# A change to a kernel

A Trainium2 kernel in Tile. Each change is traced through the code before it is run; then its result is given, and at the end why.

## The inputs

From the reference program:

~~~python
D_MODEL = 1024
BATCH = 1
SEQ = 512
DEPTH = 2
D_MIX = D_MODEL
N_MIXERS = 4
G_WIDTH = D_MIX // N_MIXERS
HEAD_DIM = 64
N_GROUP_HEADS = G_WIDTH // HEAD_DIM
D_FF = 2816
RMS_EPS = 1e-6
POOL_WINDOWS = (2, 4, 8, 16)
POOL_CH = G_WIDTH // len(POOL_WINDOWS)
RWKV_HEADS = N_GROUP_HEADS
RWKV_N = HEAD_DIM
RWKV_W_RANK = 64
RWKV_A_RANK = 32
RWKV_G_RANK = 64
RWKV_SIZES = (G_WIDTH, G_WIDTH, G_WIDTH, RWKV_W_RANK, RWKV_A_RANK, RWKV_G_RANK)
RWKV_COLS = sum(RWKV_SIZES)
RWKV_LN_EPS = 64e-5
NSA_HEADS = N_GROUP_HEADS
NSA_CMP_LEN = 32
NSA_CMP_STRIDE = 16
NSA_CMP_HIDDEN = 128
NSA_SEL_BLOCK = 64
NSA_TOP_N = 16
NSA_WINDOW = 512
NSA_QBLK = 64
NSA_FORCE_BONUS = 1e4
NSA_NEG = -1e9
NSA_SIZES = (G_WIDTH,) + (HEAD_DIM,) * 6 + (3 * NSA_HEADS,)
NSA_COLS = sum(NSA_SIZES)
CONV_WIDTH = 3
CONV_COLS = 3 * G_WIDTH
P_SIZES = (G_WIDTH, RWKV_COLS, NSA_COLS, CONV_COLS)
P_TOTAL = sum(P_SIZES)
kernel_name = "hybrid_parallel_heads_block"
~~~

The reference program's inputs, by name, type and shape:

~~~text
x: float32 [1, 512, 1024]
ffn1_norm: float32 [2, 1024]
ffn1_w_gate: float32 [2, 1024, 2816]
ffn1_w_up: float32 [2, 1024, 2816]
ffn1_w_down: float32 [2, 2816, 1024]
mix_norm: float32 [2, 1024]
w_in: float32 [2, 1024, 2604]
pool_w: float32 [2, 4, 64, 64]
pool_scale: float32 [2, 256]
rwkv_mu: float32 [2, 928]
rwkv_w0: float32 [2, 256]
rwkv_w_up: float32 [2, 64, 256]
rwkv_a0: float32 [2, 256]
rwkv_a_up: float32 [2, 32, 256]
rwkv_g_up: float32 [2, 64, 256]
rwkv_k_k: float32 [2, 256]
rwkv_k_a: float32 [2, 256]
rwkv_r_k: float32 [2, 4, 64]
rwkv_ln_w: float32 [2, 256]
rwkv_ln_b: float32 [2, 256]
nsa_q_norm: float32 [2, 64]
nsa_k_norm: float32 [2, 3, 64]
nsa_cmp_pos: float32 [2, 32, 64]
nsa_cmp_k_w1: float32 [2, 2048, 128]
nsa_cmp_k_w2: float32 [2, 128, 64]
nsa_cmp_v_w1: float32 [2, 2048, 128]
nsa_cmp_v_w2: float32 [2, 128, 64]
conv_w: float32 [2, 3, 256]
w_out: float32 [2, 1024, 1024]
ffn2_norm: float32 [2, 1024]
ffn2_w_gate: float32 [2, 1024, 2816]
ffn2_w_up: float32 [2, 1024, 2816]
ffn2_w_down: float32 [2, 2816, 1024]
~~~

## The kernel

This version passes the check below. Parts that the changes do not touch are left out, as marked.

~~~python
import math
from contextlib import ExitStack
import numpy as np
import concourse.bass as bass
import concourse.tile as tile
from concourse import mybir
from concourse._compat import with_exitstack
F32 = mybir.dt.float32
F32R = mybir.dt.float32r
I32 = mybir.dt.int32
AF = mybir.ActivationFunctionType
ALU = mybir.AluOpType
AX = mybir.AxisListType
PSUM = bass.MemoryType.PSUM
P = 128
DEPTH = 2
D = 1024
S = 512
FF = 2816
NF = FF // P
NFH = NF // 2
NCH = D // P
HD = 64
C = 64
NC = S // C
NEG = -1e9
RMS_EPS = 1e-6
LN_EPS = 64e-5
DECAY = math.exp(-0.5)
GELU_A = 0.044715
GELU_B = math.sqrt(2.0 / math.pi)
SHIFTED = ["L0", "L1", "k0", "r0", "v0", "k1", "r1", "v1"]
NAMES = "L0 L1 k0 r0 v0 KV k1 r1 v1 KS q0 q1 VS a0 a1 c0 u0 b0 c1 u1 b1".split()
NT = len(NAMES)
def _layout(entries):
    off, pos = {}, 0
    for name, width in entries:
        off[name] = (pos, width)
        pos += width
    return off, pos
CST, NCST = _layout([
# ... lines 42 to 44 left out
VEC, NVEC = _layout([
# ... lines 46 to 48 left out
MAT, NMAT = _layout([("wg", 256), ("aup", 256), ("pw", 256), ("w2k", 128), ("w2v", 64)])
def _constants():
    c = np.zeros((P, NCST), np.float32)
    def put(name, a):
        o, w = CST[name]
        c[:, o:o + w] = np.asarray(a, np.float32).reshape(P, w)
# ... lines 55 to 81 left out
    put("sl", np.broadcast_to(np.tile(slopes, 4)[None], (P, 16)))
    return c
class Net:
    PRI = (0, 0, 300, 2000, 3000)
    def __init__(self, ctx, tc):
        self.ctx, self.tc, self.nc = ctx, tc, tc.nc
        pool = lambda name, bufs, **kw: ctx.enter_context(tc.tile_pool(name=name, bufs=bufs, **kw))
        self.cst = pool("cst", 1)
        self.vp = pool("vp", 2)
        self.hp = pool("hp", 1)
# ... lines 92 to 95 left out
        self.ps = pool("ps", 1, space=PSUM)
        self.dr = pool("dr", 1, space=bass.MemoryType.DRAM)
        self.n = 0
    def nm(self, s):
        self.n += 1
        return f"{s}_{self.n}"
    def psum(self, tag, bufs):
        return self.ps.tile([P, 512], F32, tag=tag, name=self.nm(tag), bufs=bufs)
    def pd(self):
        return self.psum("d", 2)
    def pr(self):
        return self.psum("r", 2)
    def pn(self):
        return self.psum("n", 2)
    def tmp(self):
        return self.tp.tile([P, 520], F32, tag="t", name=self.nm("t"))
    def small(self, n, tag, dt=F32, bufs=2):
        return self.sm.tile([P, n], dt, tag=tag, name=self.nm(tag), bufs=bufs)
    def constants(self, cst):
        t = self.cst.tile([P, NCST], F32, tag="cst", name="cst")
        self.nc.sync.dma_start(t, cst)
        self.c = {k: t[:, o:o + w] for k, (o, w) in CST.items()}
        self.ident = self.c["ident"]
    def zeros(self):
        zero = self.tmp()
        self.nc.gpsimd.memset(zero, 0.0)
        self.adram = self.dr.tile([P, 1040], F32, tag="a", name="adram")
        self.tdram = self.dr.tile([2, P, 1040], F32, tag="t", name="tdram")
        for k in range(2):
            for q in range(2):
                self.nc.sync.dma_start(self.tdram[k, 64 * q:64 * q + 64].rearrange("b (s w) -> (b s) w", w=520), zero)
    def vectors(self, vec):
        nc = self.nc
        v = self.vp.tile([P, NVEC], F32, tag="vec", name=self.nm("vec"))
        nc.sync.dma_start(v, vec)
        self.v = {k: v[:, o:o + w] for k, (o, w) in VEC.items()}
    def derive(self, mat):
        nc = self.nc
        m = self.vp.tile([P, NMAT], F32, tag="mat", name=self.nm("mat"), bufs=1)
        nc.sync.dma_start(m, mat)
        d = self.vp.tile([P, 24], F32, tag="der", name=self.nm("der"))
        self.m = {k: m[:, o:o + w] for k, (o, w) in MAT.items()}
        self.om = d[:, 0:8]
        nc.vector.tensor_scalar(self.om, self.v["mu"], -1.0, 1.0, ALU.mult, ALU.add)
# ... lines 140 to 158 left out
        for _ in range(3):
# ... lines 160 to 162 left out
    def wload(self, src, n):
        w = self.wst.tile([P, 2048], F32, tag="w", name=self.nm("w"))
        self.nc.sync.dma_start(w[:, :n], src)
        return w
    def split(self, w, n):
        hi = self.wsp.tile([P, 1024], F32R, tag="wh", name=self.nm("wh"))
        lo = self.wsp.tile([P, 1024], F32R, tag="wl", name=self.nm("wl"))
        self.cut(hi[:, :n], lo[:, :n], w)
        return hi, lo
    def cut(self, hi, lo, w):
        self.nc.scalar.copy(hi, w)
        self.nc.vector.tensor_sub(lo, w, hi.bitcast(F32))
    def mm3(self, ps, wh, wl, xh, xl, n, first=True, last=True, order=None):
        for i, k in enumerate(order or range(n)):
            sl = slice(k * P, (k + 1) * P)
            self.nc.tensor.matmul(ps, wh[:, sl], xh[:, k], start=(first and i == 0), stop=False)
            self.nc.tensor.matmul(ps, wh[:, sl], xl[:, k], start=False, stop=False)
            self.nc.tensor.matmul(ps, wl[:, sl], xh[:, k], start=False, stop=(last and i == n - 1))
    def feed(self, c, g, h, square=True):
        nc = self.nc
        x = self.x[:, c]
        nc.scalar.activation(h[0][:, c], x, AF.Copy, scale=g[:, c:c + 1])
        nc.vector.scalar_tensor_tensor(h[1][:, c], x, g[:, c:c + 1], h[0][:, c].bitcast(F32), ALU.mult, ALU.subtract)
        if square:
            self.square(c)
    def square(self, c):
        nc = self.nc
        x = self.x[:, c]
        if c == 0:
            nc.scalar.activation(self.sq, x, AF.Square)
            return
        t = self.tmp()[:, :S]
        nc.scalar.activation(t, x, AF.Square)
        (nc.vector if c % 2 else nc.gpsimd).tensor_add(self.sq, self.sq, t)
    def htiles(self, pool):
        return [pool.tile([P, NCH, S], F32R, tag=t, name=self.nm(t)) for t in ("hh", "hl")]
    def stats(self):
        nc = self.nc
        st = self.psum("c", 1)
        for i in range(4):
            nc.tensor.matmul(st[:, i:i + 1], self.sq[:, i * P:(i + 1) * P], self.c["ones"], start=True, stop=True)
        v = self.small(4, "nv")
        nc.vector.tensor_scalar(v, st[:, 0:4], 1.0 / D, RMS_EPS, ALU.mult, ALU.add)
        y = self.small(4, "ny")
        self.rsqrt(v, y, [P, 4])
        self.inv = y
    def spread(self):
        nc = self.nc
        y = self.inv
        bc = self.psum("o", 1)
        for i in range(4):
            nc.tensor.transpose(bc[:, i * P:(i + 1) * P], y[:, i:i + 1].to_broadcast([P, P]), self.ident)
        self.rs = self.vp.tile([P, S], F32, tag="rs", name=self.nm("rs"), bufs=1)
        nc.scalar.copy(self.rs, bc)
    def gateup(self, wgu, ff):
        if self.pre:
            ws, self.pre = self.pre, None
            return ws
        w = self.wload(wgu[:, ff], 2048)
        return [self.split(w[:, o:o + 1024], 1024) for o in (0, 1024)]
    def act(self, ah, al, pg, pu):
        nc = self.nc
        t = self.tmp()[:, :S]
        nc.vector.tensor_mul(t, pg, self.rs)
        th = self.tmp()[:, :S]
        nc.scalar.activation(th, t, AF.Tanh, scale=0.5)
        nc.vector.scalar_tensor_tensor(th, th, 1.0, t, ALU.add, ALU.mult)
        nc.vector.tensor_mul(th, th, pu)
        nc.scalar.copy(ah, th)
        nc.gpsimd.tensor_sub(al, th, ah.bitcast(F32))
    def ffn(self, h, wgu, wd, g, spill):
        nc = self.nc
        nh = None
        with self.tc.tile_pool(name=self.nm("ap"), bufs=1) as ap:
            for half in range(2):
                ah = ap.tile([P, NFH, S], F32R, tag="ah", name=self.nm("ah"))
                al = ap.tile([P, NFH, S], F32R, tag="al", name=self.nm("al"))
# ... lines 240 to 279 left out
    def mix(self, h, win, wout, cmpk, cmpv, g):
# ... lines 281 to 283 left out
        def tilep(i):
# ... lines 285 to 297 left out
            else:
# ... lines 299 to 302 left out
                self.mp = self.mes.enter_context(self.tc.tile_pool(name=self.nm("mp"), bufs=1))
# ... lines 304 to 309 left out
        hp = self.hes.enter_context(self.tc.tile_pool(name=self.nm("h2"), bufs=1))
# ... lines 311 to 323 left out
    def open_x(self):
        self.xes = ExitStack()
        xp = self.xes.enter_context(self.tc.tile_pool(name=self.nm("xp"), bufs=1))
        self.sq = xp.tile([P, S], F32, tag="sq", name=self.nm("sq"))
        xp.tile([P, 72], F32, tag="gap", name=self.nm("gap"))
        self.x = xp.tile([P, NCH, S], F32, tag="x", name=self.nm("x"))
    def mt(self, name, shape, dt=F32, bufs=None):
        kw = {} if bufs is None else {"bufs": bufs}
        return self.mp.tile(shape, dt, tag=name, name=self.nm(name), **kw)
    def homes(self):
        self.L0 = self.mt("L0", [P, S])
        self.uring()
        for n in ("cblk0", "cblk1", "q0", "q1"):
            self.mt(n, [P, S])
        self.mt("T32", [P, 256], bufs=2)
    def yt(self, c):
        t = self.mt({0: "cblk0", 1: "cblk1", 6: "q0", 7: "q1"}[c], [P, S])
        self.y[c] = t
        return t
    def mixers(self, tilep, cmpk, cmpv):
# ... lines 344 to 348 left out
        PR = self.PRI
        raw = {}
        st = {}
        def at(off, fn, *a):
            save = self.tc.cur_priority
            self.tc.cur_priority = p0 + off
            r = fn(*a)
            self.tc.cur_priority = save
            return r
        def take(i, ps):
            n = NAMES[i]
            if n in SHIFTED:
                sh[n] = self.shift(ps, i)
            else:
                t = self.ring() if n in ("VS", "KV") else self.mt(n, [P, S])
                nc.vector.tensor_mul(t, ps, self.rs)
                raw[n] = t
            if "L0" in sh and "L1" in sh and "rw" not in st:
                st["rw"] = Rwkv(self, sh)
            for j in range(2):
                if all(n in sh for n in ("L0", "L1", f"k{j}", f"r{j}", f"v{j}")) and j not in st:
                    st[j] = 1
                    st["rw"].prep(j)
            if n == "KV":
                st["cmp"] = self.compress(self.cmp_blocks(raw[n]), cmpk, cmpv)
            if all(n in raw for n in ("KV", "q0", "q1", "KS", "VS")) and "L1" in sh and "u" not in st:
                st["u"] = at(PR[1], self.nsa, raw, sh["L1"], st["cmp"]) if PR[1] else self.nsa(raw, sh["L1"], st["cmp"])
        first = [tilep(i) for i in range(2)]
        for i in range(2):
            take(i, first[i])
        for i in range(2, 13):
            take(i, tilep(i))
        rw = st["rw"]
        units = st["u"]
        at(PR[0], rw.solve)
        late = self.conv(1, tilep, 18)
        def filler():
            for j in range(2):
                self.pool(j, tilep(13 + j))
            for piece in self.conv(0, tilep, 15):
                piece()
        at(PR[4], filler)
        def chain(g):
            for _ in rw.chain(g):
                pass
            rw.out(g)
        for k, _ in enumerate(units):
            if k in (1, 3, 5):
                at(PR[4] + 10 * k, late[k // 2])
            if k == 5:
                self.yh = self.hp.tile([P, NCH, S], F32R, tag="hh", name=self.nm("yh"))
                self.yl = self.hp.tile([P, NCH, S], F32R, tag="hl", name=self.nm("yl"))
        at(PR[2], chain, 0)
        at(PR[2] + 200, chain, 1)
        for c in (0, 1, 6, 7, 4, 5):
            at(PR[4] + 100, self.put, c, slice(0, S), self.y[c])
        self.tc.cur_priority = p0 + 10000
    def put(self, c, sl, src):
        self.nc.scalar.copy(self.yh[:, c, sl], src)
        self.nc.vector.tensor_sub(self.yl[:, c, sl], src, self.yh[:, c, sl].bitcast(F32))
    def ring(self):
        return self.mt("s", [P, S], bufs=7)
    def rring(self):
        return self.mt("s", [P, S], F32R, bufs=7)
    def uring(self):
        return self.mt("u", [P, 16 + S], bufs=3)
    def shift(self, ps, i):
        nc = self.nc
        name = NAMES[i]
        mi = SHIFTED.index(name)
        p = self.tmp()[:, :S]
        nc.vector.tensor_mul(p, ps, self.rs)
        m = self.tmp()
        nc.gpsimd.memset(m[:, 0:1], 0.0)
        nc.scalar.activation(m[:, 1:S + 1], p, AF.Copy, scale=self.v["mu"][:, mi:mi + 1])
        if name[0] == "L":
            t = self.L0 if name == "L0" else self.mt(name, [P, S])
        else:
            if name[0] == "v":
                vt = self.mt(name, [P, C + S])
                t = vt[:, C:]
                if name == "v0":
                    self.v0 = vt
                    nc.gpsimd.memset(vt[:, 0:C], 0.0)
            else:
                t = self.mt("kr", [P, S], bufs=4)
        nc.vector.scalar_tensor_tensor(t, p, self.om[:, mi:mi + 1], m[:, 0:S], ALU.mult, ALU.add)
        return t
    def headnorm(self, sqs, eps, psum, tmp):
        nc = self.nc
        rows = 2 * len(sqs)
        pst = psum()
        for k, sq in enumerate(sqs):
            for i in range(4):
                o = rows * i + 2 * k
                nc.tensor.matmul(pst[:, o:o + 2], sq[:, i * P:(i + 1) * P], self.c["bd"][:, 0:P:HD],
                                 start=True, stop=True)
        v = self.small(4 * rows, f"hv{rows}")
        y = self.small(4 * rows, f"hy{rows}")
        if eps is None:
            nc.vector.tensor_scalar(v, pst[:, 0:4 * rows], 1e-24, None, ALU.max)
        else:
            nc.vector.tensor_scalar(v, pst[:, 0:4 * rows], 1.0 / HD, eps, ALU.mult, ALU.add)
        self.rsqrt(v, y, [P, 4 * rows])
        y3 = y.rearrange("p (i r) -> p i r", r=rows)
        for k in range(len(sqs)):
            w = tmp()[:, :S]
            nc.scalar.copy(w.rearrange("p (i a b) -> p i a b", i=4, b=HD),
                           y3[:, :, 2 * k:2 * k + 2].unsqueeze(3).to_broadcast([P, 4, 2, HD]))
            b = psum()
            for i in range(4):
                nc.tensor.transpose(b[:, i * P:(i + 1) * P], w[:, i * P:(i + 1) * P], self.ident)
            yield b
    def nsa(self, raw, L1, cmp):
        nc = self.nc
        v, c = self.v, self.c
        Q = [raw["q0"], raw["q1"]]
        KS, VS = raw["KS"], raw["VS"]
        VT = self.mt("VT", [P, 2, 4, P], F32R)
        pv = self.pn()
        for i in range(4):
            nc.tensor.transpose(pv[:, i * P:(i + 1) * P], VS[:, i * P:(i + 1) * P], self.ident)
        for br in range(2):
            src = pv.rearrange("p (i d) -> p i d", i=4)[:, :, 64 * br:64 * br + 64]
# ... lines 473 to 483 left out
        for br, hs in enumerate(halves):
# ... lines 485 to 495 left out
        pg = self.pn()
# ... lines 497 to 506 left out
        def at(fn, *a):
            nonlocal p1
            save, self.tc.cur_priority = self.tc.cur_priority, p1
            r = fn(*a)
            p1, self.tc.cur_priority = self.tc.cur_priority, save
            return r
# ... lines 513 to 568 left out
        def run():
            yt = self.mt("T16", [P, 2, S])
            self.y[4], self.y[5] = yt[:, 0], yt[:, 1]
            prev = None
            for u in units:
                sc = at(scores, *u)
                if prev is not None:
                    at(values, *prev)
                prev = (sc, *u)
                yield
            at(values, *prev)
# ... lines 580 to 630 left out
        pk = self.pn()
# ... lines 632 to 657 left out
    def compressed(self, Q, kbd, vc, gh):
# ... lines 659 to 666 left out
        E = self.mt("KS", [P, S]).rearrange("p (i h n) -> p i h n", i=4, h=4)
        ef = E.rearrange("p i h n -> p (i h n)")
        e3 = E.rearrange("p i h n -> p (i h) n")
        bc = lambda a: a.unsqueeze(2).to_broadcast([P, 16, 32])
# ... lines 671 to 685 left out
    def conv(self, j, tilep, i):
# ... lines 687 to 689 left out
        def gate():
            pc = tilep(i)
            st["c"] = self.uring()[:, :S]
            nc.vector.tensor_mul(st["c"], pc, self.rs)
            nc.gpsimd.tensor_mul(st["c"], st["c"], self.rs)
        def taps():
            pu = tilep(i + 1)
            z = self.uring()[:, :S + 2]
            nc.gpsimd.memset(z[:, 0:2], 0.0)
            nc.vector.tensor_mul(z[:, 2:], st["c"], pu)
            t = self.yt(6 + j)
            nc.scalar.activation(t, z[:, 0:S], AF.Copy, scale=cw[:, j:j + 1])
            for w in (1, 2):
                nc.vector.scalar_tensor_tensor(t, z[:, w:w + S], cw[:, 2 * w + j:2 * w + j + 1], t, ALU.mult, ALU.add)
            nc.gpsimd.tensor_mul(t, t, self.rs)
        def close():
            pb = tilep(i + 2)
            nc.vector.tensor_mul(self.y[6 + j], self.y[6 + j], pb)
        return [gate, taps, close]
    def pool(self, j, pa):
        nc = self.nc
        u = self.uring()
        nc.gpsimd.memset(u[:, 0:16], 0.0)
        nc.vector.tensor_mul(u[:, 16:], pa, self.rs)
        a = self.uring()
        b = self.uring()
        add = nc.gpsimd.tensor_add
        add(a[:, 1:], u[:, 1:], u[:, :-1])
        nc.gpsimd.memset(a[:, 0:1], 0.0)
        if j == 1:
            nc.gpsimd.memset(b[:, 0:2], 0.0)
            add(b[:, 2:], a[:, 2:], a[:, :-2])
            nc.gpsimd.memset(a[:, 0:4], 0.0)
            add(a[:, 4:], b[:, 4:], b[:, :-4])
        sh = 2 if j == 0 else 8
        nc.gpsimd.tensor_copy(b[0:64, 16:], a[0:64, 16:])
        add(b[64:, 16:], a[64:, 16:], a[64:, 16 - sh:S + 16 - sh])
        tot = b[:, 16:]
        fix = self.c["pfix"][:, j * 16:(j + 1) * 16]
        nc.vector.tensor_mul(a[:, 0:16], tot[:, 0:16], fix)
        nc.vector.scalar_tensor_tensor(tot, tot, self.c["pinv"][:, j:j + 1], u[:, 16:], ALU.mult, ALU.subtract)
        nc.vector.tensor_sub(tot[:, 0:16], a[:, 0:16], u[:, 16:32])
        pp = self.pn()
        nc.tensor.matmul(pp, self.m["pw"][:, j * P:(j + 1) * P], tot, start=True, stop=True)
        nc.scalar.activation(self.yt(j), pp, AF.Copy, scale=self.v["ps"][:, j:j + 1])
class Rwkv:
    def __init__(self, net, sh):
        self.net, self.sh = net, sh
        nc = net.nc
        self.T0 = sh["L0"]
        nc.scalar.activation(self.T0, self.T0, AF.Tanh, scale=net.c["sc"])
        nc.vector.tensor_scalar(self.T0[64:], self.T0[64:], 0.5, 0.5, ALU.mult, ALU.add)
        self.sav = net.mt("sav", [P, NC, 2, 2, HD])
        self.KR, self.AK, self.W, self.bv = [], [], [], []
        self.Hb = []
        for i in range(5):
            h = net.mt(f"H{i}", [P, 2, P])
            nc.gpsimd.memset(h, 0.0)
            self.Hb.append(h)
    def prep(self, j):
        net = self.net
        nc, v, c, sh, sav = net.nc, net.v, net.c, self.sh, self.sav
        js = slice(j * P, (j + 1) * P)
        k, r, vv = sh[f"k{j}"], sh[f"r{j}"], sh[f"v{j}"]
        psw = net.pr()
        nc.tensor.matmul(psw, net.m["wg"][0:64, js], self.T0[0:64], start=True, stop=True)
        lw = net.tmp()[:, :S]
        nc.scalar.activation(lw, psw, AF.Tanh, bias=net.hw0[:, j:j + 1], scale=0.5)
        nc.vector.tensor_scalar(lw, lw, -0.5 * DECAY, -0.5 * DECAY, ALU.mult, ALU.add)
        psa = net.pr()
        nc.tensor.matmul(psa, net.m["aup"][0:32, js], sh["L1"][0:32], start=True, stop=True)
        tha = net.tmp()[:, :S]
        nc.scalar.activation(tha, psa, AF.Tanh, bias=net.ha0[:, j:j + 1], scale=0.5)
        cs = net.tmp()[:, :S]
        nc.vector.tensor_tensor_scan(cs, c["rmask"], lw, 0.0, ALU.mult, ALU.add)
        E = net.tmp()[:, :NC * (C + 1)].rearrange("p (a b) -> p a b", b=C + 1)
        nc.gpsimd.memset(E[:, :, 0:1], 1.0)
        nc.scalar.activation(E[:, :, 1:], cs.rearrange("p (a b) -> p a b", b=C), AF.Exp)
        Em = net.tmp()[:, :S].rearrange("p (a b) -> p a b", b=C)
        nc.scalar.activation(Em, cs.rearrange("p (a b) -> p a b", b=C), AF.Exp, scale=-1.0)
        w = net.mt(f"W{j}", [P, NC])
        nc.gpsimd.tensor_copy(w, E[:, :, C])
        self.W.append(w)
        sq = net.tmp()[:, :S]
        nc.scalar.activation(sq, k, AF.Square, scale=v["kk"][:, j:j + 1])
        rb = next(net.headnorm([sq], None, net.pr, net.tmp))
        kk = net.tmp()[:, :S]
        nc.vector.scalar_tensor_tensor(kk, k, v["kk"][:, j:j + 1], rb, ALU.mult, ALU.mult)
        kr = net.mt(f"KR{j}", [P, NC, 2, C])
        r3 = lambda a: a.rearrange("p (a b) -> p a b", b=C)
        nc.vector.tensor_mul(kr[:, :, 0], r3(kk), E[:, :, 0:C])
        nc.vector.tensor_mul(kr[:, :, 1], r3(r), E[:, :, 1:])
        ak = net.mt(f"AK{j}", [P, NC, 2, C])
        nc.vector.scalar_tensor_tensor(kk, tha, 1.0, kk, ALU.add, ALU.mult)
        nc.vector.scalar_tensor_tensor(ak[:, :, j], r3(kk), -0.5, Em, ALU.mult, ALU.mult)
        nc.vector.tensor_scalar(tha, tha, net.hka[:, j:j + 1], net.oka[:, j:j + 1], ALU.mult, ALU.add)
        nc.vector.tensor_mul(tha, tha, k)
        nc.vector.tensor_mul(ak[:, :, 1 - j], r3(tha), Em)
        nc.vector.scalar_tensor_tensor(tha, tha, v["rk"][:, j:j + 1], r, ALU.mult, ALU.mult)
        for g in range(2):
            pv = net.pr()
            for cc in range(4):
                ch = 4 * g + cc
                if j == 0:
                    nc.tensor.transpose(pv[:, cc * P:(cc + 1) * P], net.v0[:, ch * C:(ch + 2) * C], net.ident)
                else:
                    nc.tensor.transpose(pv[0:64, cc * P:(cc + 1) * P], vv[:, ch * C:(ch + 1) * C], net.ident)
            hs = slice(64 * (1 - j), 64 * (2 - j))
            nc.scalar.copy(sav[hs, 4 * g:4 * g + 4, j].rearrange("p a b d -> p a (b d)"),
                           pv[hs].rearrange("p (a b) -> p a b", b=P))
        pb = net.pr()
        nc.tensor.matmul(pb, c["bd"], tha, start=True, stop=True)
        nc.vector.tensor_mul(vv, vv, pb)
        self.bv.append(vv)
        self.KR.append(kr)
        self.AK.append(ak)
    def chain(self, g):
        net = self.net
        nc, sav, KR, W = net.nc, self.sav, self.KR, self.W
        M, T64 = self.M, self.T64
        for cc in range(4):
            ch = 4 * g + cc
            H = self.Hb[ch % 5]
            pr = net.psum("c", 1)
            for j in range(2):
                a, b = slice(64 * j, 64 * j + 64), slice(64 * (1 - j), 64 * (2 - j))
                if ch > 0:
                    nc.tensor.matmul(pr[a, 0:P], KR[j][:, ch, 0], H[:, j], start=True, stop=False)
                for hp in range(2):
                    o = pr[a, hp * 64:hp * 64 + 64]
                    nc.tensor.matmul(o, M[b, j, hp, ch, 0], sav[b, ch, j, hp], start=(ch == 0),
                                     stop=(ch == 0 or hp == 1))
            R = net.mt("R", [P, P], bufs=2)
            nc.scalar.copy(R, pr[:, :P])
            pa = net.psum("c", 1)
            for j in range(2):
                a = slice(64 * j, 64 * j + 64)
                for hp in range(2):
                    hs = slice(64 * hp, 64 * hp + 64)
                    nc.tensor.matmul(pa[a, hs], T64[a, hp, ch], R[a, hs], start=True, stop=True)
            nc.scalar.copy(sav[0:64, ch, 0].rearrange("p b d -> p (b d)"), pa[0:64, :P])
            nc.vector.tensor_copy(sav[64:, ch, 1].rearrange("p b d -> p (b d)"), pa[64:, :P])
            if ch == NC - 1:
                yield
                return
            phs = net.psum("c", 1)
            for j in range(2):
                for hp in range(2):
                    hs = slice(64 * hp, 64 * hp + 64)
                    nc.tensor.matmul(phs[hs, j * 64:j * 64 + 64],
                                     self.AK[j][:, ch].rearrange("p a b -> p (a b)")[:, hs], sav[:, ch, j, hp],
                                     start=True, stop=True)
            Hn = self.Hb[(ch + 1) % 5]
            for hp in range(2):
                hs = slice(64 * hp, 64 * hp + 64)
                p3 = phs[hs, 0:P].rearrange("p (j v) -> p j v", v=HD)
                if ch == 0:
                    nc.vector.tensor_copy(Hn[hs, :, hs], p3)
                else:
                    for j in range(2):
                        nc.vector.scalar_tensor_tensor(Hn[hs, j, hs], H[hs, j, hs], W[j][hs, ch:ch + 1],
                                                       p3[:, j], ALU.mult, ALU.add)
            yield
    def out(self, g):
        net = self.net
        nc, v, sav, KR = net.nc, net.v, self.sav, self.KR
        M = self.M
        py = []
        for j in range(2):
            p = net.pr()[:, 0:256]
            p4 = p.rearrange("p (c h v) -> p c h v", c=2, h=2)
            for cc in range(4):
                ch = 4 * g + cc
                H = self.Hb[ch % 5]
                par = slice(64 * (ch % 2), 64 * (ch % 2) + 64)
                if ch > 0:
                    nc.tensor.matmul(p4[par, cc // 2].rearrange("p h v -> p (h v)"), KR[j][:, ch, 1], H[:, j],
                                     start=True, stop=False)
                for hp in range(2):
                    nc.tensor.matmul(p4[par, cc // 2, hp], M[:, j, hp, ch, 1], sav[:, ch, j, hp], start=(ch == 0),
                                     stop=(ch == 0 or hp == 1))
            py.append(p)
        y = self.ln(py)
        pt = net.pr()
        for j in range(2):
            for cc in range(2):
                i = 2 * j + cc
                nc.tensor.transpose(pt[:, i * P:(i + 1) * P], y[:, j, cc].rearrange("p h v -> p (h v)"), net.ident)
        ts_ = slice(256 * g, 256 * g + 256)
        t = net.tmp()[:, :S]
        for j in range(2):
            tj = t[:, 256 * j:256 * j + 256]
            nc.scalar.activation(tj, pt[:, 256 * j:256 * j + 256], AF.Identity, bias=v["lnb"][:, j:j + 1],
                                 scale=v["lnw"][:, j:j + 1])
            nc.vector.tensor_add(tj, tj, self.bv[j][:, ts_])
        pg = net.pr()
        for j in range(2):
            nc.tensor.matmul(pg[:, 256 * j:256 * j + 256], net.m["wg"][64:, j * P:(j + 1) * P], self.T0[64:, ts_],
                             start=True, stop=True)
        nc.vector.tensor_mul(t, t, pg)
        for j in range(2):
            net.put(2 + j, ts_, t[:, 256 * j:256 * j + 256])
    def ln(self, py):
        net = self.net
        nc = net.nc
        bc = lambda a: a.unsqueeze(2).to_broadcast([P, 4, HD])
        y = net.tmp()[:, :S].rearrange("p (j c h v) -> p j c h v", j=2, c=2, h=2)
        yf = y.rearrange("p j c h v -> p j (c h) v")
        mu = net.small(8, "lmu")
        for j in range(2):
            nc.vector.tensor_reduce(mu[:, 4 * j:4 * j + 4], py[j].rearrange("p (a v) -> p a v", v=HD), AX.X, ALU.add)
        nc.vector.tensor_scalar(mu, mu, 1.0 / HD, None, ALU.mult)
        for j in range(2):
            nc.vector.tensor_sub(yf[:, j], py[j].rearrange("p (a v) -> p a v", v=HD), bc(mu[:, 4 * j:4 * j + 4]))
        t = net.tmp()[:, :S]
        nc.scalar.activation(t, y.rearrange("p j c h v -> p (j c h v)"), AF.Square)
        var = net.small(8, "lvar")
        nc.vector.tensor_reduce(var, t.rearrange("p (a v) -> p a v", v=HD), AX.X, ALU.add)
        nc.vector.tensor_scalar(var, var, 1.0 / HD, LN_EPS, ALU.mult, ALU.add)
        rs = net.small(8, "lrs")
        net.rsqrt(var, rs, [P, 8])
        ya = y.rearrange("p j c h v -> p (j c h) v")
        nc.vector.tensor_mul(ya, ya, rs.unsqueeze(2).to_broadcast([P, 8, HD]))
        return y
    def solve(self):
        net = self.net
        nc, c, KR, AK, W = net.nc, net.c, self.KR, self.AK, self.W
        dma = nc.sync.dma_start
        M = net.mt("M", [P, 2, 2, NC, 2, C])
        for j in range(2):
            for hp in range(2):
                hs = slice(64 * hp, 64 * hp + 64)
                for g in range(2):
                    pm = net.pr()
                    for i in range(4):
                        ch = 4 * g + i
                        nc.tensor.matmul(pm[:, i * P:(i + 1) * P], AK[j][hs, ch].rearrange("p a b -> p (a b)"),
                                         KR[j][hs, ch].rearrange("p a b -> p (a b)"), start=True, stop=True)
                    nc.vector.tensor_mul(M[:, j, hp, 4 * g:4 * g + 4].rearrange("p c a b -> p c (a b)"),
                                         pm.rearrange("p (i a) -> p i a", i=4),
                                         c["msk"].unsqueeze(1).to_broadcast([P, 4, P]))
        ad, td = net.adram, net.tdram
        av = ad.rearrange("(j b s) w -> j b (s w)", j=2, s=4)[:, :, 0:C * C].rearrange("j b (s t) -> j s b t", t=C)
        for j in range(2):
            dma(av[j], M[64 * j:64 * j + 64, j, :, :, 0].rearrange("s h c t -> s (h c) t"))
        blk = net.mt("T32", [P, 256], bufs=2).rearrange("p (a b) -> p a b", b=16)
        dma(blk, ad[:, 0:1024].rearrange("b (i t) -> b i t", t=C)[:, :, 0:16])
        Tb = net.tmp()[:, :S].rearrange("p (k a b) -> p k a b", k=2, a=16)
        tmp = net.tmp()
        eng = nc.vector
        nc.gpsimd.memset(Tb, 0.0)
        nc.gpsimd.memset(Tb[:, 0].rearrange("p a b -> p (a b)")[:, 0:256:17], 1.0)
        T = Tb[:, 0]
        for s in range(15):
            n = 15 - s
            m = tmp[:, :n * (s + 1)].rearrange("p (a b) -> p a b", b=s + 1)
            eng.tensor_mul(m, blk[:, s, s + 1:16].unsqueeze(2).to_broadcast([P, n, s + 1]),
                           T[:, s, 0:s + 1].unsqueeze(1).to_broadcast([P, n, s + 1]))
            eng.tensor_add(T[:, s + 1:, 0:s + 1], T[:, s + 1:, 0:s + 1], m)
        eng.tensor_copy(Tb[:, 1], T.rearrange("p a b -> p b a"))
        T16 = net.mt("T16", [P, 2, NC, C])
        TT = net.mt("TT", [P, 2, NC, C])
        for k in range(2):
# ... lines 953 to 955 left out
        for k in range(2):
            for j in range(2):
                dma((T16, TT)[k][64 * j:64 * j + 64].rearrange("s h c t -> s (h c) t"), tv[k, j])
        f = lambda t: t.rearrange("p c t -> p (c t)")
        pair = lambda t, n: t.rearrange("p (c t) -> p c t", t=n)
        insts = [(j, cc) for cc in range(NC) for j in range(2)]
        top = lambda j: slice(64 * j, 64 * j + 32)
        bot = lambda j: slice(64 * j + 32, 64 * j + 64)
        NO, U, pt, p2, T32 = {}, {}, {}, {}, {}
        for hp in range(2):
            NO[hp] = pair(net.tmp()[:, :S], C)
            for j in range(2):
                a = slice(64 * j, 64 * j + 64)
                nc.gpsimd.tensor_mul(NO[hp][a], M[a, j, hp, :, 0], c["off1"][a].unsqueeze(1).to_broadcast([64, NC, C]))
            pu = net.pr()
            for j, cc in insts:
                a = slice(64 * j, 64 * j + 64)
                nc.tensor.matmul(pu[a, cc * C:cc * C + C], NO[hp][a, cc], T16[a, hp, cc], start=True, stop=True)
            U[hp] = pair(net.tmp()[:, :S], C)
            nc.scalar.copy(f(U[hp]), pu)
        for hp in range(2):
            p2 = net.pr()
            for j, cc in insts:
                o = cc * 32
                nc.tensor.matmul(p2[top(j), o:o + 32], TT[top(j), hp, cc, 0:32], U[hp][top(j), cc, 0:32], start=True, stop=True)
            T32[hp] = net.mt("T32", [P, 256], bufs=2).rearrange("p (c t) -> p c t", t=32)
            for j in range(2):
                nc.vector.tensor_add(T32[hp][top(j)], pair(p2[top(j), 0:256], 32), T16[top(j), hp, :, 0:32])
            pt = net.pr()
            for j, cc in insts:
                a = slice(64 * j, 64 * j + 64)
                nc.tensor.matmul(pt[a, cc * C:cc * C + C], U[hp][a, cc], TT[a, hp, cc], start=True, stop=True)
            nc.vector.tensor_add(f(TT[:, hp]), f(TT[:, hp]), pt)
        for hp in range(2):
            p3 = net.pr()
            for j, cc in insts:
                o = cc * 32
                nc.tensor.matmul(p3[bot(j), o:o + 32], M[top(j), j, hp, cc, 0, 32:64], T32[hp][top(j), cc],
                                 start=True, stop=True)
            for j in range(2):
                nc.scalar.copy(f(T32[hp][bot(j)]), p3[bot(j), 0:256])
        for hp in range(2):
            p4 = net.pr()
            for j, cc in insts:
                o = cc * 32
                nc.tensor.matmul(p4[top(j), o:o + 32], T32[hp][bot(j), cc], TT[bot(j), hp, cc, 32:64],
                                 start=True, stop=True)
            for j in range(2):
                nc.vector.tensor_copy(TT[top(j), hp, :, 32:64], pair(p4[top(j), 0:256], 32))
        for g in range(2):
            for j in range(2):
                ake = net.tmp()[:, :S].rearrange("p (a b) -> p a b", b=P)
                akv = AK[j][:, 4 * g:4 * g + 4].rearrange("p c a b -> p c (a b)")
                nc.vector.tensor_mul(ake, akv, W[j][:, 4 * g:4 * g + 4].unsqueeze(2).to_broadcast([P, 4, P]))
                pk = net.pr()
                for cc in range(4):
                    nc.tensor.transpose(pk[:, cc * P:(cc + 1) * P], ake[:, cc], net.ident)
                nc.scalar.copy(akv, pk.rearrange("p (c a) -> p c a", c=4))
        self.M, self.T64 = M, TT
@with_exitstack
def tile_hybrid_trunk(ctx, tc, x, cst, vec, mat, win, wout, g1, d1, g2, d2, cmpk, cmpv, out):
    nc = tc.nc
    net = Net(ctx, tc)
    net.open_x()
    net.xd = net.dr.tile([P, NCH, S], F32, tag="xd", name="xd")
    net.out = out
    net.vectors(vec[0])
    w = net.wst.tile([P, 2048], F32, tag="w", name="w_first")
    nc.sync.dma_start(w[:, :1024], g1[0][:, 0, :1024])
    for c in range(NCH):
        nc.sync.dma_start(net.x[:, c], x[c * P:(c + 1) * P])
    nc.sync.dma_start(w[:, 1024:], g1[0][:, 0, 1024:])
    net.constants(cst)
    h = net.htiles(net.hp)
    net.pre = [net.split(w[:, :1024], 1024)]
    for c in range(NCH):
        net.feed(c, net.v["g1"], h, False)
    net.pre.append(net.split(w[:, 1024:], 1024))
    for c in range(NCH):
        net.square(c)
    def late():
        net.derive(mat[0])
        net.zeros()
    net.late = late
    for l in range(DEPTH):
        h = net.ffn(h, g1[l], d1[l], net.v["gm"], True)
        h = net.mix(h, win[l], wout[l], cmpk[l], cmpv[l], net.v["g2"])
        if l + 1 < DEPTH:
            net.vectors(vec[l + 1])
            net.derive(mat[l + 1])
            h = net.ffn(h, g2[l], d2[l], net.v["g1"], False)
            net.hes.close()
        else:
            net.ffn(h, g2[l], d2[l], None, False)
    net.hes.close()
    net.xes.close()
def _arrange(i):
    L = DEPTH
    f = lambda n: np.asarray(i[n])
    def chan(a):
        return a.reshape(L, -1, P).transpose(0, 2, 1)
    W = f("w_in")
    A, B = 0, 256
    N = B + 928
    V = N + 652
# ... lines 1061 to 1071 left out
    for n in NAMES:
        for e in cols[n]:
            parts.append(W[:, :, e[0]:e[0] + e[1]] if isinstance(e, tuple) else e)
    win = np.concatenate(parts, 2).reshape(L, NCH, P, NT, P).transpose(0, 2, 3, 1, 4).reshape(L, P, NT, D)
    wout = f("w_out").reshape(L, NCH, P, NCH, P).transpose(0, 2, 3, 1, 4).reshape(L, P, NCH, D)
    def gu(n):
        a = np.stack([f(f"{n}_w_gate"), f(f"{n}_w_up")], 1)
        return a.reshape(L, 2, NCH, P, NF, P).transpose(0, 3, 4, 1, 2, 5).reshape(L, P, NF, 2 * D)
    def dn(n):
        a = f(f"{n}_w_down").reshape(L, 2, NFH, P, NCH, P)
        return a.transpose(0, 3, 1, 4, 2, 5).reshape(L, P, 2, NCH, NFH * P)
    mu = f("rwkv_mu")
# ... lines 1084 to 1087 left out
    vecs = [chan(f("ffn1_norm")), chan(f("mix_norm")), chan(f("ffn2_norm")), chan(mus), chan(f("rwkv_w0")),
            chan(f("rwkv_a0")), chan(f("rwkv_k_k")), chan(f("rwkv_k_a")), chan(f("rwkv_r_k").reshape(L, 256)),
            chan(f("rwkv_ln_w")), chan(f("rwkv_ln_b")), chan(np.tile(f("nsa_q_norm"), (1, 2))),
            chan(np.concatenate([kn[:, 1], kn[:, 2]], 1)), chan(np.tile(kn[:, 0], (1, 2))),
# ... lines 1092 to 1094 left out
    def put(name, a, r0=0, c0=0):
        o = MAT[name][0] + c0
        mat[:, r0:r0 + a.shape[1], o:o + a.shape[2]] = a
# ... lines 1098 to 1103 left out
    put("w2k", np.tile(f("nsa_cmp_k_w2"), (1, 1, 2)))
# ... lines 1105 to 1111 left out
def kernel(**inputs):
# ... lines 1113 to 1116 left out
    for name, a in _arrange(inputs).items():
        a = np.ascontiguousarray(a)
        arrays[f"in_{name}"] = a
        args.append(nc.dram_tensor(f"in_{name}", a.shape, mybir.dt.from_np(a.dtype), kind="ExternalInput").ap())
    out = nc.dram_tensor("out", (D, S), F32, kind="ExternalOutput").ap()
# ... lines 1122 to 1126 left out
~~~

## The check

Each version is built for the chip and then run in the instruction-level simulator with its race detector on. The run must end, and the outputs must be finite and agree with the reference within bounds. A version can fail by a data race, a semaphore race, a deadlock, NaN or inf, wrong values, a read of memory that it has not written, or a refusal by the build. The simulator fills memory that was never written with NaN and refuses most reads of bytes that still belong to an earlier tile. Tile gives a tile its slot at its first write; tiles of one tag take their slots in the order in which the code first writes them, while other ready work may be reordered; a deadlock over slots is found when the kernel is built.

## Change 1, to the kernel above

~~~diff
--- before.py
+++ after.py
@@ -389,8 +389,7 @@
                 piece()
         at(PR[4], filler)
         def chain(g):
-            for _ in rw.chain(g):
-                pass
+            rw.chain(g)
             rw.out(g)
         for k, _ in enumerate(units):
             if k in (1, 3, 5):
@@ -407,9 +406,9 @@
         self.nc.scalar.copy(self.yh[:, c, sl], src)
         self.nc.vector.tensor_sub(self.yl[:, c, sl], src, self.yh[:, c, sl].bitcast(F32))
     def ring(self):
-        return self.mt("s", [P, S], bufs=7)
+        return self.mt("s", [P, S], bufs=6)
     def rring(self):
-        return self.mt("s", [P, S], F32R, bufs=7)
+        return self.mt("s", [P, S], F32R, bufs=6)
     def uring(self):
         return self.mt("u", [P, 16 + S], bufs=3)
     def shift(self, ps, i):
@@ -741,11 +740,7 @@
         nc.vector.tensor_scalar(self.T0[64:], self.T0[64:], 0.5, 0.5, ALU.mult, ALU.add)
         self.sav = net.mt("sav", [P, NC, 2, 2, HD])
         self.KR, self.AK, self.W, self.bv = [], [], [], []
-        self.Hb = []
-        for i in range(5):
-            h = net.mt(f"H{i}", [P, 2, P])
-            nc.gpsimd.memset(h, 0.0)
-            self.Hb.append(h)
+        self.H = net.mt("H", [P, NC, 2, HD])
     def prep(self, j):
         net = self.net
         nc, v, c, sh, sav = net.nc, net.v, net.c, self.sh, self.sav
@@ -803,53 +798,88 @@
         self.bv.append(vv)
         self.KR.append(kr)
         self.AK.append(ak)
+    def early(self, M):
+        net = self.net
+        nc, sav, KR, AK, W = net.nc, self.sav, self.KR, self.AK, self.W
+        self.KT = net.mt("KT", [P, NC, 2, HD])
+        for g in range(2):
+            pk, pm = net.pr(), net.pr()
+            for j in range(2):
+                a, b = slice(64 * j, 64 * j + 64), slice(64 * (1 - j), 64 * (2 - j))
+                for cc in range(4):
+                    ch = 4 * g + cc
+                    nc.tensor.matmul(pk[a, cc * P:(cc + 1) * P], KR[j][:, ch, 0], net.ident, start=True, stop=True)
+                    for hp in range(2):
+                        o = cc * P + hp * HD
+                        nc.tensor.matmul(pm[a, o:o + HD], M[b, j, hp, ch, 0], sav[b, ch, j, hp], start=True, stop=True)
+            nc.scalar.copy(self.KT[:, 4 * g:4 * g + 4].rearrange("p c h k -> p (c h k)"), pk)
+            self.take(g, pm)
+        for g in range(2):
+            for j in range(2):
+                ake = net.tmp()[:, :S].rearrange("p (a b) -> p a b", b=P)
+                akv = AK[j][:, 4 * g:4 * g + 4].rearrange("p c a b -> p c (a b)")
+                nc.vector.tensor_mul(ake, akv, W[j][:, 4 * g:4 * g + 4].unsqueeze(2).to_broadcast([P, 4, P]))
+                pk = net.pr()
+                for cc in range(4):
+                    nc.tensor.transpose(pk[:, cc * P:(cc + 1) * P], ake[:, cc], net.ident)
+                nc.scalar.copy(akv, pk.rearrange("p (c a) -> p c a", c=4))
+    def take(self, g, ps):
+        nc, sav = self.net.nc, self.sav
+        for j, copy in enumerate((nc.scalar.copy, nc.vector.tensor_copy)):
+            a = slice(64 * j, 64 * j + 64)
+            copy(sav[a, 4 * g:4 * g + 4, j].rearrange("p c h v -> p c (h v)"), ps[a].rearrange("p (c x) -> p c x", c=4))
+    def carry(self):
+        net = self.net
+        nc, sav, KR, AK, M, T64 = net.nc, self.sav, self.KR, self.AK, self.M, self.T64
+        each = lambda g: [(j, cc, hp, 4 * g + cc, slice(64 * j, 64 * j + 64)) for cc in range(4) for j in range(2)
+                          for hp in range(2)]
+        for g in range(2):
+            pg, pu = net.pr(), net.pr()
+            for j, cc, hp, ch, a in each(g):
+                o = cc * P + hp * HD
+                nc.tensor.matmul(pg[a, o:o + HD], T64[a, hp, ch], self.KT[a, ch, hp], start=True, stop=True)
+            for j, cc, hp, ch, a in each(g):
+                o = cc * P + hp * HD
+                nc.tensor.matmul(pu[a, o:o + HD], T64[a, hp, ch], sav[a, ch, j, hp], start=True, stop=True)
+            for j, copy in enumerate((nc.scalar.copy, nc.vector.tensor_copy)):
+                a = slice(64 * j, 64 * j + 64)
+                copy(M[a, j, :, 4 * g:4 * g + 4, 0], pg[a].rearrange("p (c h k) -> p h c k", c=4, h=2))
+            self.take(g, pu)
+        for g in range(2):
+            pp, pk = net.pr(), net.pr()
+            for j, cc, hp, ch, a in each(g):
+                hs, o = slice(64 * hp, 64 * hp + 64), j * 256 + cc * HD
+                nc.tensor.matmul(pp[hs, o:o + HD], M[a, j, hp, ch, 0], AK[j][a, ch].rearrange("p a b -> p (a b)")[:, hs],
+                                 start=True, stop=True)
+            for j, cc, hp, ch, a in each(g):
+                hs, o = slice(64 * hp, 64 * hp + 64), j * 256 + cc * HD
+                nc.tensor.matmul(pk[hs, o:o + HD], M[a, j, hp, ch, 0], M[a, j, hp, ch, 1], start=True, stop=True)
+            for j in range(2):
+                part = lambda p: p[:, 256 * j:256 * j + 256].rearrange("p (c k) -> p c k", c=4)
+                cs = slice(4 * g, 4 * g + 4)
+                nc.scalar.copy(KR[j][:, cs, 0], part(pp))
+                nc.vector.tensor_add(KR[j][:, cs, 1], KR[j][:, cs, 1], part(pk))
     def chain(self, g):
         net = self.net
-        nc, sav, KR, W = net.nc, self.sav, self.KR, self.W
-        M, T64 = self.M, self.T64
-        for cc in range(4):
-            ch = 4 * g + cc
-            H = self.Hb[ch % 5]
-            pr = net.psum("c", 1)
+        nc, sav, KR, AK, W, H = net.nc, self.sav, self.KR, self.AK, self.W, self.H
+        for ch in range(4 * g, min(4 * g + 4, NC - 1)):
+            p = net.psum("c", 1)
             for j in range(2):
-                a, b = slice(64 * j, 64 * j + 64), slice(64 * (1 - j), 64 * (2 - j))
-                if ch > 0:
-                    nc.tensor.matmul(pr[a, 0:P], KR[j][:, ch, 0], H[:, j], start=True, stop=False)
-                for hp in range(2):
-                    o = pr[a, hp * 64:hp * 64 + 64]
-                    nc.tensor.matmul(o, M[b, j, hp, ch, 0], sav[b, ch, j, hp], start=(ch == 0),
-                                     stop=(ch == 0 or hp == 1))
-            R = net.mt("R", [P, P], bufs=2)
-            nc.scalar.copy(R, pr[:, :P])
-            pa = net.psum("c", 1)
-            for j in range(2):
-                a = slice(64 * j, 64 * j + 64)
+                o = slice(j * HD, j * HD + HD)
                 for hp in range(2):
                     hs = slice(64 * hp, 64 * hp + 64)
-                    nc.tensor.matmul(pa[a, hs], T64[a, hp, ch], R[a, hs], start=True, stop=True)
-            nc.scalar.copy(sav[0:64, ch, 0].rearrange("p b d -> p (b d)"), pa[0:64, :P])
-            nc.vector.tensor_copy(sav[64:, ch, 1].rearrange("p b d -> p (b d)"), pa[64:, :P])
-            if ch == NC - 1:
-                yield
-                return
-            phs = net.psum("c", 1)
-            for j in range(2):
-                for hp in range(2):
-                    hs = slice(64 * hp, 64 * hp + 64)
-                    nc.tensor.matmul(phs[hs, j * 64:j * 64 + 64],
-                                     self.AK[j][:, ch].rearrange("p a b -> p (a b)")[:, hs], sav[:, ch, j, hp],
-                                     start=True, stop=True)
-            Hn = self.Hb[(ch + 1) % 5]
-            for hp in range(2):
-                hs = slice(64 * hp, 64 * hp + 64)
-                p3 = phs[hs, 0:P].rearrange("p (j v) -> p j v", v=HD)
-                if ch == 0:
-                    nc.vector.tensor_copy(Hn[hs, :, hs], p3)
-                else:
-                    for j in range(2):
-                        nc.vector.scalar_tensor_tensor(Hn[hs, j, hs], H[hs, j, hs], W[j][hs, ch:ch + 1],
-                                                       p3[:, j], ALU.mult, ALU.add)
-            yield
+                    nc.tensor.matmul(p[hs, o], AK[j][:, ch].rearrange("p a b -> p (a b)")[:, hs], sav[:, ch, j, hp],
+                                     start=True, stop=(ch == 0))
+                if ch > 0:
+                    for hp in range(2):
+                        hs = slice(64 * hp, 64 * hp + 64)
+                        nc.tensor.matmul(p[hs, o], KR[j][hs, ch, 0], H[hs, ch, j], start=False, stop=True)
+            if ch == 0:
+                nc.vector.tensor_copy(H[:, 1].rearrange("p j v -> p (j v)"), p[:, 0:P])
+            else:
+                for j in range(2):
+                    nc.vector.scalar_tensor_tensor(H[:, ch + 1, j], H[:, ch, j], W[j][:, ch:ch + 1],
+                                                   p[:, j * HD:j * HD + HD], ALU.mult, ALU.add)
     def out(self, g):
         net = self.net
         nc, v, sav, KR = net.nc, net.v, self.sav, self.KR
@@ -860,14 +890,12 @@
             p4 = p.rearrange("p (c h v) -> p c h v", c=2, h=2)
             for cc in range(4):
                 ch = 4 * g + cc
-                H = self.Hb[ch % 5]
                 par = slice(64 * (ch % 2), 64 * (ch % 2) + 64)
-                if ch > 0:
-                    nc.tensor.matmul(p4[par, cc // 2].rearrange("p h v -> p (h v)"), KR[j][:, ch, 1], H[:, j],
-                                     start=True, stop=False)
                 for hp in range(2):
-                    nc.tensor.matmul(p4[par, cc // 2, hp], M[:, j, hp, ch, 1], sav[:, ch, j, hp], start=(ch == 0),
-                                     stop=(ch == 0 or hp == 1))
+                    hs, o = slice(64 * hp, 64 * hp + 64), p4[par, cc // 2, hp]
+                    nc.tensor.matmul(o, M[:, j, hp, ch, 1], sav[:, ch, j, hp], start=True, stop=(ch == 0))
+                    if ch > 0:
+                        nc.tensor.matmul(o, KR[j][hs, ch, 1], self.H[hs, ch, j], start=False, stop=True)
             py.append(p)
         y = self.ln(py)
         pt = net.pr()
@@ -934,6 +962,7 @@
             dma(av[j], M[64 * j:64 * j + 64, j, :, :, 0].rearrange("s h c t -> s (h c) t"))
         blk = net.mt("T32", [P, 256], bufs=2).rearrange("p (a b) -> p a b", b=16)
         dma(blk, ad[:, 0:1024].rearrange("b (i t) -> b i t", t=C)[:, :, 0:16])
+        self.early(M)
         Tb = net.tmp()[:, :S].rearrange("p (k a b) -> p k a b", k=2, a=16)
         tmp = net.tmp()
         eng = nc.vector
@@ -1002,16 +1031,8 @@
                                  start=True, stop=True)
             for j in range(2):
                 nc.vector.tensor_copy(TT[top(j), hp, :, 32:64], pair(p4[top(j), 0:256], 32))
-        for g in range(2):
-            for j in range(2):
-                ake = net.tmp()[:, :S].rearrange("p (a b) -> p a b", b=P)
-                akv = AK[j][:, 4 * g:4 * g + 4].rearrange("p c a b -> p c (a b)")
-                nc.vector.tensor_mul(ake, akv, W[j][:, 4 * g:4 * g + 4].unsqueeze(2).to_broadcast([P, 4, P]))
-                pk = net.pr()
-                for cc in range(4):
-                    nc.tensor.transpose(pk[:, cc * P:(cc + 1) * P], ake[:, cc], net.ident)
-                nc.scalar.copy(akv, pk.rearrange("p (c a) -> p c a", c=4))
         self.M, self.T64 = M, TT
+        self.carry()
 @with_exitstack
 def tile_hybrid_trunk(ctx, tc, x, cst, vec, mat, win, wout, g1, d1, g2, d2, cmpk, cmpv, out):
     nc = tc.nc
~~~

### Trace

1. The hunks in order.
- `mixers.chain`: `rw.chain(g)` becomes a plain call.
- `ring`/`rring`: tag "s" goes from 7 to 6 slots.
- `Rwkv.__init__`: five zeroed `H{i}` tiles give way to one `H` of [P, 8, 2, 64], with no memset.
- New `early`: tile `KT`; PSUM tag "r" (2 slots) holds `pk` and `pm` together; writes `sav[a, .., j]` through `take`; holds the moved AK scale-and-transpose.
- New `carry`: "r" pairs `pg`/`pu`, `pp`/`pk`; rewrites `sav`, `M[a, j, :, :, 0]`, `KR[j]`.
- `chain`: one "c" tile per chunk, ch 0..6, writes `H[:, ch+1]`; tag "R" is gone.
- `out`: per `hp`, a `start=True` matmul, then a K=64 matmul on `KR[j][hs]`, `H[hs]`.
- `solve`: calls `early(M)` after the `blk` DMA, `carry()` at its end; the AK block is removed.

2. Partly unseen: solve lines 953-955, and the users of "s" in `nsa`, `scores`, `values`, `compress`. Whether six "s" slots suffice cannot be formed from the printed lines.

3. SBUF per partition. Removed: five H tiles of 1024 B = 5120, "R" 2 × 512 = 1024, one "s" slot 2048; total 8192 B. Added: `H` 4096 and `KT` 4096; total 8192 B. Net growth is zero.

4. Is every first read preceded by a write? `prep` writes `sav[hs, .., j]` with `hs = slice(64*(1-j), 64*(2-j))`, which is `b`; `early` reads `sav[b, ch, j, hp]`. `take` writes `sav[a, .., j]` for g = 0, 1 before `carry` reads it. `pk[a, cc*128 : +128]` and `pm[a, o : o+64]`, o = 0, 64, ..., 448, fill both halves and all 512 columns. `H[:, 0]` is never read: ch = 0 only copies into `H[:, 1]`, and both matmul readers sit under `if ch > 0`. No unwritten byte is read.

5. Does the moved AK overwrite come too early? `early` is called after the M loop, the only reader of the untransposed AK in `solve`; Tile tracks that write-after-read. `M[a, j, :, :, 0]` is read by the `av[j]` DMA, the `NO` product and `p3`, all traced before `carry` overwrites it.

6. Algebra. Old: R = kk^T H + M_b0^T v, U = T^T R. New: `KT` = kk^T by the identity matmul, columns (hp, k); G = T^T KT goes to `M[a, j, hp, ch, 0]`; U0 = T^T (M_b0^T v) goes to `sav[a]`. State: AK^T sav0 + (AK_a^T G) H; `pp` = G^T AK_a, used as lhsT, gives exactly that. Output: M_1^T sav0 + (r^T + M_a1^T G) H; `pk` = G^T M_a1 is added onto `KR[j][:, cs, 1]`. The offsets `j*256 + cc*64` match `part`. The formulas agree with the old ones.

7. Slots of "r". Each loop holds two tiles at once, `pk, pm` or `pg, pu` or `pp, pk`, and the readers of both are traced before the next pair is written. Two slots hold two tiles; no cycle arises here.

8. Written-bits in `chain`, ch = 1, j = 0, o = 0:64. `p[0:64]` start, `p[64:128]` start: these clear bits in quadrants 0-1 and 2-3 separately. The two `start=False` matmuls then find their bits set and add. j = 1 clears the bank's bits only after j = 0 is complete, and the data stay. In `out`, each `o` gets its start and its add back to back, before the next start on the same `par`. The Trainium skill, "PSUM — Partial Sum Buffer", states that `first_mm` clears bits, not data, over the bank on the written quadrants, so the sums hold.

9. Row tiles sharing a bank. The same page states that different row tiles may not access one bank at once, that software must synchronise them, and that two such writes of one tiling mode into one bank × quadrant raise the collision error. The row tile is the operands' start partition, per the Trainium skill, "TensorE: Matmul & The Clock Gate", which also states that matmuls in distinct row groups run concurrently. Tile gives two TensorE instructions queue order only. Each new K=64 matmul is tested.
- `early` `pm`: j = 0 uses rows 64:128 into quadrants 0-1; j = 1 rows 0:64 into quadrants 2-3. Disjoint.
- `carry` `pg`, `pu`: rows `a` into partitions `a`. Disjoint quadrants.
- `chain`: rows `hs` into partitions `hs`. Disjoint among the K=64 pair.
- `carry` `pp`: `nc.tensor.matmul(pp[hs, o:o + HD], M[a, j, hp, ch, 0], AK[j][a, ch]...[:, hs])`. The rows follow j, the output partitions follow hp. Order from `each(0)`, cc = 0:
 (j0, hp0) rows 0:64, partitions 0:64, columns 0:64;
 (j0, hp1) rows 0:64, partitions 64:128, columns 0:64;
 (j1, hp0) rows 64:128, partitions 0:64, columns 256:320;
 (j1, hp1) rows 64:128, partitions 64:128, columns 256:320.
 The first and third write quadrants 0-1 of one bank from different row tiles; the second and fourth do so in quadrants 2-3. cc = 1 returns to rows 0:64 at columns 64:128; cc = 3 ends at columns 448:512 with the same pattern. All 16 matmuls have inputs ready before the loop, so no data dependency puts a wait among them. The columns are disjoint, but the conflict goes by bank × quadrant.

10. The `pk` loop of `carry` repeats this: rows `a`, output `pk[hs, j*256 + cc*64]`, one bank, both g.

11. `out`: `o = p4[par, cc//2, hp]`. hp = 0 uses rows 0:64, hp = 1 rows 64:128, both into partitions `par` of one bank. A full-row K=128 matmul stands between them and occupies every row group, which makes this overlap doubtful; it is a possible fault, and later in the program.

12. Removed blocks. The `H{i}` memsets, the `R` copies and the `yield`s carried no wait that other code relied on; Tile derives dependencies from the accesses that remain. All new PSUM reads are on ScalarE or VectorE, each with one PSUM input.

13. Weighing. Space, initialisation, slots of "r", written-bits and formulas close. The six-slot "s" ring could deadlock at build, but that is only possible and rests on unseen lines. The `pp` matmuls of `carry`, g = 0, layer 0, put row tiles 0 and 64 into one bank × quadrant with nothing but queue order, on every schedule, and come before `chain` and `out`. The forecast is a PSUM bank conflict between TensorE writes, either flagged by the race detector or caught earlier; the former is the likelier report.

Verdict before the run: it fails with a data race (chance of passing: 25 in 100).

### Result

The version failed with a data race.

~~~text
PsumBankConflict: PSUM bank conflict (core 0): PE WRITE(r_594_3859) and the earlier PE WRITE(r_594_3859) both use PSUM bank 3, partitions 0-31, and nothing orders them: the earlier instruction is PE instruction #2462 and engine PE is only synchronized with PE instructions through #2440. PSUM collision: two Tensor Engine matmuls from different row tiles (stationary operands at SBUF partitions 0 and 64, tiling mode 64x64) write the same PSUM bank quadrant (partitions 0-63 and 0-63) without ordering. The PE array runs different row tiles of one tiling mode concurrently; on trn2 this is NRT error 1004 (PSUM_COLLISION) at 4 or more fp32 columns per matmul and silently wrong sums at 1-2 columns.
Prior Instruction I-3861 :  PE Matmult wait:S[DVE_49]>=464 out=[dt.float32@r_594_3859_set:[[512, 64], [1, 64]]] in=[dt.float32@AK0_418_2778_set:[[1024, 64], [1, 64]], dt.float32@M_547_3400_set:[[4096, 64], [1, 64]]] start_tensor_calc=True stop_tensor_calc=True tile_size=(64, 64) tile_position=(0, 0) 
Current Instruction I-3863 :  PE Matmult out=[dt.float32@r_594_3859_set+256:[[512, 64], [1, 64]]] in=[dt.float32@AK1_495_3121_set+65536:[[1024, 64], [1, 64]], dt.float32@M_547_3400_set+264192:[[4096, 64], [1, 64]]] start_tensor_calc=True stop_tensor_calc=True tile_size=(64, 64) tile_position=(64, 0) 
~~~

## Trying a fix

Step 9 found it: I-3861 reads AK0 at row tile 0 and I-3863 reads AK1 at row tile 64, both into `pp`, r_594, bank 3. Steps 10 and 11 name the siblings `pk` and `out`. Each of the two K=64 row tiles gets its own bank in these places: one by `j` in `carry`, one by `hp` in `out`.

~~~diff
--- before.py
+++ after.py
@@ -847,17 +847,17 @@
             self.take(g, pu)
         for g in range(2):
-            pp, pk = net.pr(), net.pr()
+            pq = [net.pr(), net.pr()]
             for j, cc, hp, ch, a in each(g):
-                hs, o = slice(64 * hp, 64 * hp + 64), j * 256 + cc * HD
-                nc.tensor.matmul(pp[hs, o:o + HD], M[a, j, hp, ch, 0], AK[j][a, ch].rearrange("p a b -> p (a b)")[:, hs],
+                hs, o = slice(64 * hp, 64 * hp + 64), cc * HD
+                nc.tensor.matmul(pq[j][hs, o:o + HD], M[a, j, hp, ch, 0], AK[j][a, ch].rearrange("p a b -> p (a b)")[:, hs],
                                  start=True, stop=True)
             for j, cc, hp, ch, a in each(g):
-                hs, o = slice(64 * hp, 64 * hp + 64), j * 256 + cc * HD
-                nc.tensor.matmul(pk[hs, o:o + HD], M[a, j, hp, ch, 0], M[a, j, hp, ch, 1], start=True, stop=True)
+                hs, o = slice(64 * hp, 64 * hp + 64), 256 + cc * HD
+                nc.tensor.matmul(pq[j][hs, o:o + HD], M[a, j, hp, ch, 0], M[a, j, hp, ch, 1], start=True, stop=True)
             for j in range(2):
-                part = lambda p: p[:, 256 * j:256 * j + 256].rearrange("p (c k) -> p c k", c=4)
+                part = lambda o: pq[j][:, o:o + 256].rearrange("p (c k) -> p c k", c=4)
                 cs = slice(4 * g, 4 * g + 4)
-                nc.scalar.copy(KR[j][:, cs, 0], part(pp))
-                nc.vector.tensor_add(KR[j][:, cs, 1], KR[j][:, cs, 1], part(pk))
+                nc.scalar.copy(KR[j][:, cs, 0], part(0))
+                nc.vector.tensor_add(KR[j][:, cs, 1], KR[j][:, cs, 1], part(256))
     def chain(self, g):
         net = self.net
@@ -885,17 +885,15 @@
         nc, v, sav, KR = net.nc, net.v, self.sav, self.KR
         M = self.M
-        py = []
+        py = [net.pr()[:, 0:256] for _ in range(2)]
+        p4 = [p.rearrange("p (j c v) -> p j c v", j=2, c=2) for p in py]
         for j in range(2):
-            p = net.pr()[:, 0:256]
-            p4 = p.rearrange("p (c h v) -> p c h v", c=2, h=2)
             for cc in range(4):
                 ch = 4 * g + cc
                 par = slice(64 * (ch % 2), 64 * (ch % 2) + 64)
                 for hp in range(2):
-                    hs, o = slice(64 * hp, 64 * hp + 64), p4[par, cc // 2, hp]
+                    hs, o = slice(64 * hp, 64 * hp + 64), p4[hp][par, j, cc // 2]
                     nc.tensor.matmul(o, M[:, j, hp, ch, 1], sav[:, ch, j, hp], start=True, stop=(ch == 0))
                     if ch > 0:
                         nc.tensor.matmul(o, KR[j][hs, ch, 1], self.H[hs, ch, j], start=False, stop=True)
-            py.append(p)
         y = self.ln(py)
         pt = net.pr()
@@ -923,11 +921,11 @@
         bc = lambda a: a.unsqueeze(2).to_broadcast([P, 4, HD])
         y = net.tmp()[:, :S].rearrange("p (j c h v) -> p j c h v", j=2, c=2, h=2)
-        yf = y.rearrange("p j c h v -> p j (c h) v")
+        yf = y.rearrange("p j c h v -> p h (j c) v")
         mu = net.small(8, "lmu")
-        for j in range(2):
-            nc.vector.tensor_reduce(mu[:, 4 * j:4 * j + 4], py[j].rearrange("p (a v) -> p a v", v=HD), AX.X, ALU.add)
+        for h in range(2):
+            nc.vector.tensor_reduce(mu[:, 4 * h:4 * h + 4], py[h].rearrange("p (a v) -> p a v", v=HD), AX.X, ALU.add)
         nc.vector.tensor_scalar(mu, mu, 1.0 / HD, None, ALU.mult)
-        for j in range(2):
-            nc.vector.tensor_sub(yf[:, j], py[j].rearrange("p (a v) -> p a v", v=HD), bc(mu[:, 4 * j:4 * j + 4]))
+        for h in range(2):
+            nc.vector.tensor_sub(yf[:, h], py[h].rearrange("p (a v) -> p a v", v=HD), bc(mu[:, 4 * h:4 * h + 4]))
         t = net.tmp()[:, :S]
         nc.scalar.activation(t, y.rearrange("p j c h v -> p (j c h v)"), AF.Square)
~~~

In `carry`, `pq[j]` takes only rows `a`; in `out`, `py[hp]` takes K=64 rows `hs` only. Both still hold two "r" slots, and SBUF does not grow. `ln` keeps the order of `y` and takes means by head. New risks are its permuted view and ScalarE and VectorE reading one `pq[j]`, which Tile serializes. The kernel was built, so the six "s" slots raise no deadlock; a later hidden fault remains possible. Chance of passing: 86 in 100.

The patched version passed the check.

The pass confirms the `carry` fault cured: each `pq[j]` takes one row tile. Whether `out` had faulted stays open; no run tested that hunk alone. The patched version was not run on a chip. Given up are overlaps: `part(0)` now waits for the second product too, ScalarE and VectorE take turns on each bank, and `ln`'s first reduce waits for the matmuls of both `j`. The printed lines show no further place.

## Why change 1 failed

The rule comes from the Trainium skill, "PSUM — Partial Sum Buffer": different row tiles of one tiling mode must not write one bank × quadrant unsynchronised, even at disjoint columns. At 64 columns per matmul a chip would raise error 1004.

Before the change, the K=64 matmuls of `chain` sent the two `j` into different partition halves, and the state and output products (`phs`, `out`) used all 128 rows.

The trace in hindsight. Step 9 decided it, with its first and third matmuls. No other step was needed for the reported pair.

Step 2 rested on left-out lines. That doubt is settled: the build found no deadlock with six "s" slots. Step 5's "only reader" did not cover the left-out lines of `solve`. The products of step 6 stand unchanged in the patched version; only their places in PSUM move, and `ln` takes its means in the order of the new tiles. The `pk` conflict of step 10 was not reached (not run). The doubt of step 11 stays open, since the patched version rewrote `out`.

To carry over. When a change adds matmuls with K of 64 or less into a shared PSUM tile, list for each one the operands' start partition and the output's bank and quadrants. Two different row tiles of one tiling mode must not write one bank × quadrant unordered, even at disjoint columns. Under Tile, queue order alone does not separate them: give each row tile its own PSUM tile or its own quadrants, unless a wait already orders the two writes.
